# A change to a kernel

A Trainium2 kernel in raw Bass. Each change is traced through the code before it is run; then its result is given, and at the end why.

## The inputs

From the reference program:

~~~python
D_MODEL = 1024
BATCH = 1
SEQ = 1024
DEPTH = 1
CHUNK = 64
N_MIXERS = 3
N_HEADS = 16
HEAD_DIM = D_MODEL // N_HEADS
Q_BLOCK = 128
SG_CHUNK = 128
SG_WIDTH = D_MODEL
SG_GROUPS = 8
SG_GROUP_DIM = SG_WIDTH // SG_GROUPS
CONV_WIDTH = 31
D_FF = 4 * D_MODEL
N_A = (DEPTH + 2) // N_MIXERS
N_B = (DEPTH + 1) // N_MIXERS
N_C = DEPTH // N_MIXERS
EPS = 1e-6
D_MIX = D_MODEL
D_POOL = D_MIX // 4
POOL_WINDOWS = (2, 4, 8, 16)
N_POOL_GROUPS = len(POOL_WINDOWS)
POOL_GROUP = D_POOL // N_POOL_GROUPS
D_RWKV = D_MIX - D_POOL
HEAD_SIZE = 64
N_RWKV_HEADS = D_RWKV // HEAD_SIZE
D_DECAY_LORA = 64
D_AAA_LORA = 64
D_GATE_LORA = 128
D_RWKV_IN = 3 * D_RWKV + D_DECAY_LORA + D_AAA_LORA + D_GATE_LORA
D_IN = D_POOL + D_RWKV_IN
N_GROUPS = 4
EXPERTS_PER_GROUP = 8
N_EXPERTS = N_GROUPS * EXPERTS_PER_GROUP
TOP_K = 2
D_EXPERT = D_MODEL // 4
ROW_BLOCK = 128
LN_EPS = 1e-5
LNX_EPS = 64e-5
DEEPNORM_ALPHA = (2.0 * DEPTH) ** 0.25
DEEPNORM_BETA = (8.0 * DEPTH) ** -0.25
def setup_inputs(seed=0):
    out = dict(first_inputs(seed))
    for name, value in second_inputs(seed + 1).items():
        if name != "x":
            out[name + "_2"] = value
    return out
def setup_inputs(seed=0):
    import zlib
    import numpy as np
    out = dict(_drawn_inputs(seed))
    spreads = {}
    factors = {'norm_mix': 4.219,
     'fox_q_norm': 5.695,
     'fox_k_norm': 6.257,
     'a0_2': 4.622,
     'k_k_2': 23.644,
     'k_a_2': 3.193,
     'lnx_b_2': 28.92,
     'ln1_b_2': 3.768,
     'router_group_b_2': 4.998,
     'router_expert_b_2': 7.635,
     'ln2_b_2': 5.52,
     'w_up_2': 4.148,
     'lnx_g_2': 3.401}
    for name, (base, spread) in spreads.items():
        noise = np.random.default_rng([zlib.crc32(name.encode()), seed]).standard_normal(out[name].shape)
        drawn = base * np.exp(spread * noise) if base else spread * noise
        out[name] = __import__('jax').numpy.asarray(drawn.astype(out[name].dtype))
    for name, factor in factors.items():
        out[name] = (out[name] * factor).astype(out[name].dtype)
    return out
~~~

## The kernel

This version passes the check below. Parts that the changes do not touch are left out, as marked.

~~~python
from contextlib import ExitStack
import concourse.bass as bass
from concourse import mybir
F32 = mybir.dt.float32
BF16 = mybir.dt.bfloat16
I32 = mybir.dt.int32
U32 = mybir.dt.uint32
ALU = mybir.AluOpType
ACT = mybir.ActivationFunctionType
AX = mybir.AxisListType
P = 128
S = 1024
D = 1024
TT = S // P
# ... lines 15 to 20 left out
FT = D_FF // P
# ... lines 22 to 79 left out
def first_columns_of_modulation(nc, dve, bank, cols, modc, finished):
# ... lines 81 to 84 left out
    nc.vector.tensor_tensor(two_rows(modc[:, 0, 1, :]), shift, two_rows(cols[:, bias:bias + KT]), ALU.add).then_inc(finished, 1)
    nc.vector.tensor_tensor(two_rows(modc[:, 0, 0, :]), scale, two_rows(cols[:, bias + KT:bias + 2 * KT]), ALU.add).then_inc(finished, 1)
# ... lines 87 to 90 left out
def modulation_columns(nc, dve, pmod, cols, n, modc, finished):
    bias, norm = KT + 3 * n * KT, KT + (6 + n) * KT
    nc.vector.tensor_tensor(modc[:, n, 1, :], pmod[:, 0:KT], cols[:, bias:bias + KT], ALU.add).then_inc(finished, 1)
    nc.vector.tensor_tensor(modc[:, n, 0, :], pmod[:, KT:2 * KT], cols[:, bias + KT:bias + 2 * KT], ALU.add).then_inc(finished, 1)
# ... lines 95 to 99 left out
def stage_norm_qkv(nc, x, cols1, w_ada, w_f, b_f, w_qkv, qk_gain, main, xres, modc, cols, silu, hT, wf, fb, ss, f_rows, gates, norm, gain, ident):
# ... lines 101 to 107 left out
    PRODUCTS = ("m1", "m2", "m5", "m6", "m7", "m4", "m3")
# ... lines 109 to 113 left out
    with Scope(nc, "qkv") as s:
# ... lines 115 to 160 left out
        with nc.Block() as block:
            @block.sync
            def _(sp):
                sp.dma_start(cols[:], cols1).then_inc(cols_in, 16)
                for t in range(TT):
                    sp.dma_start(xres[:, t, :], x[t * P:(t + 1) * P, :]).then_inc(x_in[t], 16)
# ... lines 167 to 181 left out
            def _(pe):
                def product(c, i, name):
# ... lines 184 to 192 left out
                    if name in ("m5", "m6", "m3", "m7"):
                        pe.wait_ge(tokens, ("m5", "m6", "m7", "m3").index(name) + 1)
                    if name in ("m5", "m6", "m7", "m4"):
                        pe.wait_ge(columns, 4 * c + ("m5", "m6", "m7", "m4").index(name) + 1)
# ... lines 197 to 273 left out
            def _(act):
# ... lines 275 to 289 left out
                nc.scalar.activation(work[:, 0, :], cols[:, 0:KT], ACT.Exp, scale=-1.0).then_inc(silu_exp, 1)
                nc.scalar.activation(st[:, 1, :], cols[:, 0:KT], ACT.Square).then_inc(table_in, 1)
# ... lines 292 to 294 left out
                def square_x(t):
                    act.wait_ge(x_in[t], 16)
                    nc.scalar.activation(xn[:, t, :], xres[:, t, :], ACT.Square, accum_out=sqsum[:, t:t + 1]).then_inc(sq_act, 1)
# ... lines 298 to 300 left out
                def scale_x(t):
                    nc.scalar.activation(xn[:, t, :], xres[:, t, :], ACT.Identity, scale=st[:, 2, t:t + 1]).then_inc(xn_act, 1)
# ... lines 303 to 342 left out
            def _(dve):
# ... lines 344 to 352 left out
                def column_sum(c, n):
# ... lines 354 to 362 left out
                    tt(out, a, b, ALU.subtract).then_inc(columns, 1)
# ... lines 364 to 437 left out
                def scale_x(t):
                    nc.vector.tensor_scalar(xn[:, t, :], xres[:, t, :], st[:, 2, t:t + 1], None, ALU.mult).then_inc(xn_dve, 1)
# ... lines 440 to 444 left out
                tt(silu[:], work[:, 0, :], cols[:, 0:KT], ALU.mult).then_inc(silu_st, 1)
                tt(silu_wide, work[:, 0, :].unsqueeze(2).to_broadcast([P, KT, GW]),
                   cols[:, 0:KT].unsqueeze(2).to_broadcast([P, KT, GW]), ALU.mult).then_inc(silu_st, 1)
# ... lines 448 to 537 left out
def stage_attention(nc, x, xres, qkv, norm, gain, tail, f_rows, w_ada, w_o, silu, ada_acc, ident):
    first = attention_turns()
    with Scope(nc, "att") as s:
# ... lines 541 to 565 left out
        def cols(w, p):
# ... lines 567 to 574 left out
        with nc.Block() as block:
            @block.sync
            def _(sp):
# ... lines 578 to 582 left out
                for p in range(HEAD_PAIRS + 2):
# ... lines 584 to 599 left out
                    sp.dma_start(qkv[:, :, cols(1, p - 2)], w_o[p - 2]).then_inc(wo_in, 16)
                sp.dma_start(xres[:, TT - 2:TT, :], x[(TT - 2) * P:S, :].rearrange("(t p) d -> p t d", p=P)).then_inc(x_back, 16)
# ... lines 602 to 838 left out
QUADS = FT // 4
# ... lines 840 to 849 left out
def finish_pass(nc, dve, C, temp, gate, xres, t0, name, ended, base, copied):
    m1, m3, m4, m5, m6, m7, m2 = (C[i] for i in ("m1", "m3", "m4", "m5", "m6", "m7", "m2"))
    done = [base]
# ... lines 853 to 859 left out
    at11 = step(nc.vector.tensor_tensor(m1, m1, m2, ALU.add))
# ... lines 861 to 873 left out
    for n, half in enumerate(halves):
# ... lines 875 to 877 left out
        scaled = step(nc.vector.tensor_tensor(out, rows_of, gate[:, cs].unsqueeze(1).to_broadcast([P, 2, NB]), ALU.mult))
        dve.wait_ge(ended, scaled)
        for side, to in targets:
            if to == half:
                xs = xres[:, t0 + 2 * side:t0 + 2 * side + 2, cs]
                step(nc.vector.tensor_tensor(xs, xs, out, ALU.add))
    return done[0]
def stage_out_mlp(nc, main, tail, early, w1, w2, w_head, t_rows, hid_rows, x_rows, sub_in, outer_out, within_out, xres, ada_acc, b_ada, cols, modc, gates, ones, ident):
    HK = KT // 2
    HALF_PASSES = len(OUTER)
    PASSES = 2 * HALF_PASSES
    SUBS = 2 * QUADS
    RING = 4
    PRODUCTS = ("m1", "m5", "m6", "m7", "m2", "m4", "m3")
    LAST_READ = {"m5": "c22", "m6": "u2", "m7": "u3", "m2": "c11", "m4": "c21", "m3": "c12"}
    PARTS = ("u2", "u3", "u4", "c22", "c11", "c21", "c12")
    with Scope(nc, "mlp") as s:
# ... lines 895 to 911 left out
        sub = xres[:].rearrange("p t d -> p (t d)")
# ... lines 913 to 919 left out
        for flat, last in ((early[:, 4 * NB:4 * NB + 6 * QB], early[:, 4 * NB + 6 * QB:4 * NB + 7 * QB]),
                           (tail[:, 4 * NB:4 * NB + 6 * QB], gates[:, 0, 0:QB])):
            table = {name: flat[:, n * QB:(n + 1) * QB] for n, name in enumerate(("m1", "m3", "m4", "m5", "m6", "m7"))}
            copies.append({"m2": last, "rows": flat[:, 0:4 * QB], **table})
# ... lines 924 to 926 left out
        OUT = ("m1", "m2", "m5", "m6", "m7", "m4", "m3")
        OUT_PARTS = ("u2", "u3", "u4", "c22", "c21", "c12")
        OUT_READ = {"m2": "c11", "m6": "u2", "m7": "u3", "m5": "c22", "m4": "c21", "m3": "c12"}
# ... lines 930 to 944 left out
        sq_done, var_ok, root, rstd_ok, xn_done, turned, h_taken = (
            s.sem(n) for n in "sq_done var_ok root rstd_ok xn_done turned h_taken".split())
# ... lines 947 to 951 left out
        clamped, parked, sub_made, raw_out = (s.sem(n) for n in "clamped parked sub_made raw_out".split())
        hid_out, hid_in, x_back = ([s.sem(f"{name}{n}") for n in range(2)] for name in ("hid_out", "hid_in", "x_back"))
        in_made, side_made = s.sem("in_made"), s.sem("side_made")
        def out_mm(q, name):
            return out_steps.index((q, name)) + 1
        def out_part_at(q, name):
            return out_parts.index((q, name)) + 1
        def out_row_at(q, name):
            return out_rows.index((q, name)) + 1
        def out_bank(q, name):
            return out_steps.index((q, name)) % 4
# ... lines 963 to 971 left out
        def up_at(n, name):
            return 7 * n + PRODUCTS.index(name) + 1
        def part_at(n, name):
            return 7 * n + PARTS.index(name) + 1
        def square_at(n, name):
            return 4 * n + ("c22", "c11", "c21", "c12").index(name) + 1
        def bank(n, name):
            extra = 0 if n < 2 else min(2 * (n - 1), 8)
            return (7 * n + PRODUCTS.index(name) + extra) % 8
# ... lines 981 to 983 left out
        def last_user(place):
            users = []
            for n in range(2 * FPAIRS):
                users += [(n, name) for name in PRODUCTS]
                if 1 <= n <= 4:
                    users += [("turn", 2 * (n - 1)), ("turn", 2 * (n - 1) + 1)]
            at = users.index(place)
# ... lines 991 to 996 left out
        def quad_done(eng, g, j):
            if j == QUADS - 1:
                eng.wait_ge(whole, 7 * g + 7)
            else:
                eng.wait_ge(down, (QUADS - 1) * g + j + 1)
        def side_at(h, name):
            return 4 * SIDE_AT[name, h] + 4
        def operand(g, i, tok, js):
            name = PASS_NAMES[g]
            if name in ("m1", "m2", "m4"):
                o, t = {"m1": (0, 0), "m2": (1, 0), "m4": (1, 1)}[name]
# ... lines 1008 to 1010 left out
        def operand_there(eng, g):
# ... lines 1012 to 1014 left out
            elif h:
                eng.wait_ge(hid_in[0 if name == "m1" else 1], 16 * QUADS)
# ... lines 1017 to 1026 left out
        for g in range(PASSES):
            ended_at.append(ended_at[-1] + ended_steps(PASS_NAMES[g]))
        with nc.Block() as block:
            @block.sync
            def _(sp):
# ... lines 1032 to 1034 left out
                def down_sums_in(n):
                    g, j = n // QUADS, n % QUADS
# ... lines 1037 to 1045 left out
                    if n >= RING:
                        quad_done(sp, (n - RING) // QUADS, (n - RING) % QUADS)
# ... lines 1048 to 1050 left out
                    sp.wait_ge(side_made, side_at(0, "m7" if o == 0 else "m3"))
                    sp.dma_start(main[:, j, 2 * o * NB:(2 * o + 2) * NB], hid_rows[2 * j + o]).then_inc(hid_in[o], 16)
                for g, off in enumerate((2 * D, 5 * D)):
                    sp.dma_start(brow[:, g, :], b_ada[off:off + D].partition_broadcast(P)).then_inc(brow_in, 16)
                pair_weights(sp, 0)
                for k in range(SUBS):
# ... lines 1057 to 1068 stand in the diff
                        down_sums_in(0)
                        down_sums_in(1)
                hidden_store(2 * FPAIRS - 1)
                down_sums_in(2)
                down_sums_in(3)
                for n in range(RING, PASSES * QUADS):
                    down_sums_in(n)
                    if n in X_BACK_AT:
                        t = X_BACK_AT.index(n)
                        sp.dma_start(xres[:, t, :], x_rows[t * P:(t + 1) * P, :]).then_inc(x_back[2 * t // TT], 16)
                    if 5 * QUADS <= n < 9 * QUADS and n % 2 == 0:
                        hidden_load((n - 5 * QUADS) // (2 * QUADS), (n - 5 * QUADS) // 2 % QUADS)
                    if n == 13 * QUADS + RING - 1:
# ... lines 1082 to 1087 left out
            def _(pe):
# ... lines 1089 to 1093 left out
                def out_product(q, name):
                    at = out_steps.index((q, name))
# ... lines 1096 to 1098 left out
                    if name in ("m5", "m6", "m7", "m3"):
                        pe.wait_ge(out_tokens, 4 * q + ("m5", "m6", "m7", "m3").index(name) + 1)
                    if q == 0 and name in ("m5", "m6", "m7", "m4"):
                        pe.wait_ge(out_cols, ("m5", "m6", "m7", "m4").index(name) + 1)
                    rows, cols_of = {"m1": (main[:, t1, 0:NB], WO11), "m2": (main[:, t1, NB:D], WO21), "m5": (OS1, OT1),
# ... lines 1104 to 1109 left out
                def turn_h(half, c):
                    if c == 0:
                        pe.wait_ge(xn_done, 4 * half + 4)
# ... lines 1113 to 1132 left out
                def bank_free(n, j, name):
                    at = 7 * j + PRODUCTS.index(name)
# ... lines 1135 to 1147 left out
                def up_pair(half, j):
# ... lines 1149 to 1165 left out
                    product(n, j, "m2", raw(0, HK), token(HK, b1))
# ... lines 1167 to 1169 left out
                def down_product(g, j, name):
                    n, batch = QUADS * g + j, j // 4
                    s1, s2, s3, s4 = (inner[batch][:, i, j % 4, :] for i in range(4))
                    lhsT = {"m1": operand(g, 0, 0, j), "m2": operand(g, 1, 0, j), "m3": s4, "m4": operand(g, 1, 1, j),
                            "m5": s1, "m6": s2, "m7": s3}[name]
                    if name == "m1":
                        pe.wait_ge(t_in[n % RING], 16 * (n // RING + 1))
                    if name in ("m5", "m6", "m7", "m3"):
                        pe.wait_ge(in_made, 4 * (2 * g + batch) + ("m5", "m6", "m7", "m3").index(name) + 1)
                    place = IN_PLACE[name]
                    rhs = ring[n % RING][:, 0:14 * P].rearrange("p (c i t) -> p i c t", c=2, i=7)[:, place]
                    last = nc.tensor.matmul(ps[:, PRODUCTS.index(name), 0:QB].rearrange("p (c t) -> p c t", c=2), lhsT=lhsT, rhs=rhs,
                                            start=j == 0, stop=j == QUADS - 1)
                    if j == QUADS - 1:
                        last.then_inc(whole, 1)
                    elif name == "m3":
                        last.then_inc(down, 1)
                def turn_residual(c):
# ... lines 1188 to 1192 left out
                    for j in range(4):
                        last = nc.tensor.transpose(ps[:, 7, j * P:(j + 1) * P], xres[:, j, c * P:(c + 1) * P], ident[:])
                    last.then_inc(x_turned, 1)
                def down_pass(g):
                    operand_there(pe, g)
                    last_pair = 2 * FPAIRS - 1
                    for i, name in enumerate(PRODUCTS):
                        if g:
                            pe.wait_ge(copied, 7 * (g - 1) + i + 1)
                        elif i == 0:
                            pe.wait_ge(part, part_at(last_pair - 1, "c12"))
                        elif i == 1:
# ... lines 1205 to 1220 stand in the diff
                    if (q, name) == (1, "m3"):
                        pe.wait_ge(gate_row, 1)
                        gate_sums(1)
                        column_sums(nc, ada_acc[1:3], ps[:, 6, :], ones).then_inc(mm_mod, 1)
                    if (q, name) == (2, "m3"):
# ... lines 1226 to 1235 left out
                for g in range(PASSES):
                    down_pass(g)
            @block.gpsimd
            def _(pool):
                pool.wait_ge(parked, 16 * TT)
# ... lines 1241 to 1255 left out
                for o in range(7):
                    pool.dma_start(t_rows[o, QUADS - 1, :, 1, 3 * P:7 * P],
                                   sub_all[:, o, 4:8, :].rearrange("p i n -> p (i n)")).then_inc(within_out, 16)
            @block.scalar
            def _(act):
                def squares(t):
                    act.wait_ge(added, out_row_at(t // 2, "c12"))
                    for h in range(2):
                        if t or h:
                            act.wait_ge(sq_done, 2 * t + h)
                        nc.scalar.activation(junk, xres[:, t, h * NB:(h + 1) * NB], ACT.Square,
# ... lines 1267 to 1271 left out
                def scaled_rows(half):
# ... lines 1273 to 1275 left out
                    for t in range(4 * half, 4 * half + 4):
                        nc.scalar.activation(xn[:, t % 4, :], xres[:, t, :], ACT.Identity, scale=st[:, 2, t:t + 1]).then_inc(xn_done, 1)
# ... lines 1278 to 1323 left out
                for g in range(PASSES):
                    if g == PASSES - 1:
# ... lines 1326 to 1330 left out
                    for i in range(7):
                        act.wait_ge(whole, 7 * g + i + 1)
                        nc.scalar.copy(copies[g % 2][PRODUCTS[i]], ps[:, i, 0:QB]).then_inc(copied, 1)
                act.wait_ge(copied, 7 * PASSES)
            @block.vector
            def _(dve):
                def sums_of(n):
                    A11, A12, A21, A22 = (w1s[:, n % 2, k0:k0 + HK, f * P:(f + 1) * P]
                                          for f, k0 in ((0, 0), (0, HK), (1, 0), (1, HK)))
                    S = [sums[n % 2][:, i, :].rearrange("p (k f) -> p k f", k=HK) for i in range(4)]
# ... lines 1341 to 1345 left out
                    yield nc.vector.tensor_tensor(S[1], S[0], A11, ALU.subtract).then_inc(summed, 1)
                    yield nc.vector.tensor_tensor(S[2], A11, A21, ALU.subtract).then_inc(summed, 1)
                    dve.wait_ge(summed, 4 * n + 2)
                    yield nc.vector.tensor_tensor(S[3], A12, S[1], ALU.subtract).then_inc(summed, 1)
                def tokens_of(half):
# ... lines 1351 to 1355 left out
                    yield nc.vector.tensor_tensor(T1, B12, B11, ALU.subtract).then_inc(tokens, 1)
# ... lines 1357 to 1359 left out
                    yield nc.vector.tensor_tensor(T2, B22, T1, ALU.subtract).then_inc(tokens, 1)
                    yield nc.vector.tensor_tensor(B12, B22, B12, ALU.subtract).then_inc(tokens, 1)
# ... lines 1362 to 1364 left out
                    yield nc.vector.tensor_tensor(T4, B21, T2, ALU.subtract).then_inc(tokens, 1)
# ... lines 1366 to 1368 left out
                def sub_sums(s, n):
# ... lines 1370 to 1374 left out
                    if n == 0:
# ... lines 1376 to 1378 left out
                        nc.vector.tensor_tensor(outer[0], sub_12, b11, ALU.subtract).then_inc(sub_made, 1)
                        nc.vector.tensor_tensor(outer[2], b22, sub_12, ALU.subtract).then_inc(sub_made, 1)
                    if n == 1:
                        dve.wait_ge(sub_made, base + 1)
                        nc.vector.tensor_tensor(outer[1], b22, outer[0], ALU.subtract).then_inc(sub_made, 1)
                        dve.wait_ge(sub_made, base + 3)
                        nc.vector.tensor_tensor(outer[3], b21, outer[1], ALU.subtract).then_inc(sub_made, 1)
                    if n == 2:
# ... lines 1387 to 1389 left out
                        nc.vector.tensor_tensor(within[0], x12, x11, ALU.subtract).then_inc(sub_made, 1)
                        nc.vector.tensor_tensor(within[2], x22, x12, ALU.subtract).then_inc(sub_made, 1)
                    if n == 3:
                        dve.wait_ge(sub_made, base + 5)
                        nc.vector.tensor_tensor(within[1], x22, within[0], ALU.subtract).then_inc(sub_made, 1)
                        dve.wait_ge(sub_made, base + 7)
                        nc.vector.tensor_tensor(within[3], x21, within[1], ALU.subtract).then_inc(sub_made, 1)
                def gather(n, j, next_tokens):
# ... lines 1398 to 1422 left out
                    add(n, "c11", corner["c11"], "m2", first_copy)
# ... lines 1424 to 1434 left out
                def inner_sums(g, batch):
# ... lines 1436 to 1446 left out
                    nc.vector.tensor_tensor(s2, s1, x11, ALU.subtract).then_inc(in_made, 1)
                    nc.vector.tensor_tensor(s3, x11, x21, ALU.subtract).then_inc(in_made, 1)
                    dve.wait_ge(in_made, base + 2)
                    nc.vector.tensor_tensor(s4, x12, s2, ALU.subtract).then_inc(in_made, 1)
                def side_sums(g):
# ... lines 1452 to 1457 left out
                    if h:
                        dve.wait_ge(hid_in[0], 16 * QUADS)
                    if (name, h) == ("m5", 1):
                        dve.wait_ge(hid_in[1], 16 * QUADS)
# ... lines 1462 to 1464 left out
                    for a in range(4):
# ... lines 1466 to 1472 left out
                        p, q, op = {"m5": lambda: (A21, A22, ALU.add), "m6": lambda: (old, A11, ALU.subtract),
                                    "m7": lambda: (A11, A21, ALU.subtract), "m3": lambda: (A12, old, ALU.subtract)}[name]()
                        nc.vector.tensor_tensor(out, p, q, op).then_inc(side_made, 1)
                def finish(g):
                    dve.wait_ge(x_back[g // HALF_PASSES], 8 * TT)
                    finish_pass(nc, dve, copies[g % 2], whole_small, gate, xres, 4 * (g // HALF_PASSES), PASS_NAMES[g],
# ... lines 1479 to 1484 left out
                def out_sum_rows(q, n):
# ... lines 1486 to 1492 left out
                    out, a, b, op = ((OS1, A21, A22, ALU.add), (OS2, OS1, A11, ALU.subtract), (A21, A11, A21, ALU.subtract),
                                     (OS4, A12, OS2, ALU.subtract))[n]
                    nc.vector.tensor_tensor(out, a, b, op).then_inc(out_tokens, 1)
                def out_sum_columns(n):
# ... lines 1497 to 1499 left out
                    nc.vector.tensor_tensor(out, a, b, ALU.subtract).then_inc(out_cols, 1)
                def out_take(q, name):
                    n = out_part_at(q, name)
                    source, other = {"c11": ("m2", out_copy[q % 2]), "u2": ("m6", out_copy[q % 2]), "u3": ("m7", out_u(q, 0)),
# ... lines 1504 to 1530 left out
                    nc.vector.tensor_tensor(xres[:, 2 * q + e, cs], xres[:, 2 * q + e, cs], out, ALU.add).then_inc(added, 1)
# ... lines 1532 to 1549 left out
                for q, name in out_parts:
# ... lines 1551 to 1558 left out
                    if (q, name) == (1, "c12"):
# ... lines 1560 to 1564 left out
                        modulation_columns(nc, dve, ps[:, 6, :], cols, 1, modc, finished)
# ... lines 1566 to 1579 left out
                for g in range(PASSES):
# ... lines 1581 to 1583 left out
                    if g + 1 < PASSES:
# ... lines 1585 to 1587 left out
                dve.wait_ge(ended, ended_at[PASSES - 1])
# ... lines 1589 to 1599 left out
class Steps:
    def __init__(self, sem, names):
        self.sem, self.names = sem, names.split()
    def at(self, i, name):
        return i * len(self.names) + self.names.index(name) + 1
# ... lines 1605 to 1607 left out
        self.ws = scope.sb("ws", [P, 3, KT, P])
        self.up = scope.sb("up", [P, 3, P])
        self.gains = scope.sb("gains", [P, PAIRS * P])
        self.cst = scope.sb("cst", [P, 4 + LEVELS + 1, WIN])
        self.head_of = scope.sb("head_of", [P, 2])
        self.keep = scope.sb("keep", [P, 2 * P])
# ... lines 1614 to 1620 stand in the diff
        ic = s.sb("ic", [P, 2, PAD])
        blank = s.sb("blank", [P, D])
        ps = s.ps("ps", [P, 8, NB])
        xT = main[:, :, 2 * D:3 * D]
        last_copies = {name: tail[:, 4 * NB + n * QB:4 * NB + (n + 1) * QB] for n, name in enumerate(("m1", "m3", "m4", "m5", "m6", "m7"))}
        last_copies["m2"], last_copies["rows"] = gate_rows[:, 0, 0:QB], tail[:, 4 * NB:4 * NB + 4 * QB]
        z = main[:, 2:6, 0:PAD + S]
        acc = main[:, 6:8, 0:PAD + S]
        dif = main[:, 0:2, D:2 * D]
        mixed = main[:, 0:2, 0:D]
        c_in, blank_ready, blanked, pre_in = s.sem("c_in"), s.sem("blank_ready"), s.sem("blanked"), s.sem("pre_in")
        mm, copied, cleared, ended = s.sem("mm"), s.sem("copied"), s.sem("cleared"), s.sem("ended")
# ... lines 1633 to 1639 stand in the diff
        with nc.Block() as block:
            @block.sync
            def _(sp):
                sp.dma_start(hc[:], head_cols).then_inc(c_in, 16)
                sp.dma_start(pw[:], pool_w).then_inc(c_in, 16)
                sp.dma_start(ic[:], inv_count).then_inc(c_in, 16)
# ... lines 1646 to 1662 left out
            def _(pe):
                def project(half, n):
                    b = place(half, n)
                    if half and b >= 4:
                        pe.wait_ge(x_taken, KT)
                    at = NB * (1 - half)
                    for k in range(KT):
                        last = nc.tensor.matmul(ps[:, b, :], lhsT=head_block(n, k), rhs=xT[:, k, at:at + NB],
                                                start=(k == 0), stop=(k == KT - 1))
                    last.then_inc(mm, 1)
                def map_pooled(half, n):
                    i = 2 * half + POOLED.index(n)
                    pe.wait_ge(c_in, 48)
                    pe.wait_ge(mapped, i + 1)
# ... lines 1677 to 1683 stand in the diff
                    if c >= 4:
                        pe.wait_ge(x_taken, c - 3)
# ... lines 1686 to 1696 stand in the diff
                    act.wait_ge(mm, place(half, n) + 1)
                    nc.scalar.copy(z[:, n, PAD + half * NB:PAD + (half + 1) * NB], ps[:, place(half, n), :]).then_inc(copied, 1)
                def scale_pooled(half, n):
                    i = 2 * half + POOLED.index(n)
# ... lines 1701 to 1723 stand in the diff
            def _(dve):
                step = [0]
                def done(ins):
                    step[0] += 1
                    ins.then_inc(v, 1)
                    dve.wait_ge(v, step[0])
                def lora_mix(half, n):
                    lo, hi = PAD + half * NB, PAD + (half + 1) * NB
                    cols = slice(half * NB, (half + 1) * NB)
                    dve.wait_ge(copied, place(half, n) + 1)
                    done(nc.vector.tensor_tensor(dif[:, n - 2, cols], z[:, n, lo - 1:hi - 1], z[:, n, lo:hi], ALU.subtract))
                    nc.vector.scalar_tensor_tensor(out=lora_in[:, n - 2, cols], in0=dif[:, n - 2, cols], scalar=hc[:, n - 2:n - 1],
                                                   in1=z[:, n, lo:hi], op0=ALU.mult, op1=ALU.add).then_inc(lora, 1)
                def pool_sums(half, n):
                    hi = PAD + (half + 1) * NB
                    dve.wait_ge(copied, place(half, n) + 1)
                    src, dst, lag, start = z[:, n, :], acc[:, 0, :], 1, PAD + half * (NB - PAD)
                    for level in range(2 + 2 * n):
                        lo = start + (2 * lag - 1) * half
                        last = level == 1 + 2 * n
                        if last:
                            done(nc.vector.tensor_tensor(dst[HS:P, lo:hi], src[HS:P, lo:hi], src[HS:P, lo - lag:hi - lag], ALU.add))
                            done(nc.vector.tensor_copy(dst[0:HS, lo:hi], src[0:HS, lo:hi]))
                        else:
                            done(nc.vector.tensor_tensor(dst[:, lo:hi], src[:, lo:hi], src[:, lo - lag:hi - lag], ALU.add))
                            src, dst, lag = dst, acc[:, (level + 1) % 2, :], 2 * lag
                    first = PAD if half == 0 else 0
                    if half == 0:
                        done(nc.vector.tensor_tensor(src[:, PAD:2 * PAD], dst[:, PAD:2 * PAD], ic[:, n, :], ALU.mult))
                        done(nc.vector.tensor_tensor(dif[:, n, 0:PAD], src[:, PAD:2 * PAD], z[:, n, PAD:2 * PAD], ALU.subtract))
                    lo = half * NB + first
                    nc.vector.scalar_tensor_tensor(out=dif[:, n, lo:(half + 1) * NB], in0=dst[:, PAD + lo:hi],
                                                   scalar=hc[:, 4 + n:5 + n], in1=z[:, n, PAD + lo:hi],
                                                   op0=ALU.mult, op1=ALU.subtract).then_inc(mapped, 1)
                finish_pass(nc, dve, last_copies, None, gate_rows[:, 1, :], xres, 4, "m3", ended, 0, lambda i: None)
                nc.vector.memset(z[:, :, 0:PAD], 0.0).then_inc(cleared, 1)
                nc.vector.memset(acc[:, :, 0:PAD], 0.0).then_inc(cleared, 1)
# ... lines 1761 to 1773 stand in the diff
    NW = UT // WIN
    HALVES = P // WIN
    MID = WIN // 2 - 1
    TOP = LEVELS - 1
    with Scope(nc, "rwkv") as s:
# ... lines 1779 to 1867 left out
        with nc.Block() as block:
            @block.sync
            def _(sp):
# ... lines 1871 to 1881 left out
                for n in range(2):
                    sp.dma_start(lora_in[:, n, :], ln_rows[n].partition_broadcast(P)).then_inc(rows_in, 16)
                sp.wait_ge(rows_in, 32)
            @block.tensor
            def _(pe):
                A_BANK, B_BANK = 6, 7
                def body(q, col, new_pair, prev, win, nxt):
# ... lines 1889 to 1891 left out
                    def decay_and_rate(unit):
# ... lines 1893 to 1896 left out
                        for n in range(2):
                            last = nc.tensor.matmul(ps[:, 4 + n, 0:UT], lhsT=up[heads(n), n, :],
                                                    rhs=lora_in[heads(n), 0, bass.ds(unit % WPAIRS * UT, UT)], start=True, stop=True)
# ... lines 1900 to 1907 left out
                    def project(n, halves):
                        if not nxt:
                            return
                        banks = (A_BANK, 4) if n == 0 else (B_BANK, 1)
                        if 0 in halves:
                            if new_pair:
                                pe.wait_ge(w_in[n], 16 * new_pair)
                            if n == 0:
                                wait(pe, act_a, u, "a")
                            else:
                                wait(pe, act_a, u, "g")
                                if win:
                                    wait(pe, act_w, q, "aw1")
                        for at in halves:
                            k, half = at // 2, at % 2
                            if n and at == 1:
                                wait(pe, dve_a, u, "n2")
                            for m in range(2):
                                last = nc.tensor.matmul(ps[heads(m), banks[half], 0:UT], lhsT=ws[heads(half), n, k, heads(m)],
                                                        rhs=columns(k, heads(half)), start=(k == 0), stop=(k == KT - 1))
                        if 2 * KT - 1 in halves:
                            last.then_inc(pe_a.sem, 1)
# ... lines 1930 to 1946 left out
                    if nxt:
# ... lines 1948 to 1953 left out
                        nc.tensor.matmul(ps[:, B_BANK, UT:2 * UT], lhsT=up[:, 2, :], rhs=lora_in[:, 1, bass.ds(col, UT)],
# ... lines 1955 to 1971 left out
                    def between(l):
                        if l == 1:
                            project(0, range(0, 4))
# ... lines 1975 to 2438 left out
def layer_norm_steps(nc, dve, src, plain, stats, mv, g_row, b_row, n, done, root_ready, rooted, plain_ready):
# ... lines 2440 to 2445 left out
    nc.vector.tensor_scalar(plain, src, mv[:, 0:1], mv[:, 2:3], ALU.subtract, ALU.mult).then_inc(plain_ready, 1)
# ... lines 2447 to 2476 left out
        self.acc = scope.sb("acc", [P, EXPERTS])
        self.lane = lane
def stage_mix_route(nc, ps, mixT, ws, rows, hres, h_dram, w_router, b_router, counts_in, tok_of_row, routing, w_gu, w_d, gu, dn,
# ... lines 2480 to 2484 left out
    with Scope(nc, "mixr") as s:
# ... lines 2486 to 2504 left out
        c_in, g_in = s.sem("c_in"), s.sem("g_in")
# ... lines 2506 to 2512 left out
        acc = routing.acc
# ... lines 2514 to 2518 left out
        with nc.Block() as block:
            @block.sync
            def _(sp):
                sp.dma_start(wr[:], w_router).then_inc(c_in, 16)
                sp.dma_start(br[:], b_router.partition_broadcast(P)).then_inc(c_in, 16)
                sp.dma_start(cnt[:], counts_in.partition_broadcast(P)).then_inc(c_in, 16)
                sp.dma_start(lc[:], ln_cols).then_inc(c_in, 16)
# ... lines 2526 to 2623 left out
            def _(act):
                def take(t):
                    act.wait_ge(turned, t + 1)
                    if t >= 2:
                        act.wait_ge(logit, t - 1)
                    for c in range(2):
                        nc.scalar.copy(hT[:, t % 2, 4 * c:4 * c + 4, :],
                                       ps[:, 4 + c, :].rearrange("p (k t) -> p k t", k=4)).then_inc(taken, 1)
# ... lines 2632 to 2648 left out
            def _(dve):
# ... lines 2650 to 2652 left out
                def done(ins):
                    step[0] += 1
                    ins.then_inc(v, 1)
                    dve.wait_ge(v, step[0])
# ... lines 2657 to 2718 left out
                for t in range(TT):
                    normalise(t)
                    if t == 0:
                        dve.wait_ge(c_in, 64)
# ... lines 2723 to 2737 left out
                tt(soft[:, 0, :], top[:, :, 2], top[:, :, 1], ALU.subtract).then_inc(exp_in, 2)
# ... lines 2739 to 2746 left out
def stage_experts_combine(nc, h_dram, w_gu, w_d, gu, dn, xg, over, tok_of_row, routing, y_dram, room, more_room, spare, rows, diag, hres,
# ... lines 2748 to 2750 left out
    with Scope(nc, "ex") as s:
# ... lines 2752 to 2770 left out
        plist, pg, ph, py = (ps[:, 2 * n:2 * n + 2, :] for n in range(4))
# ... lines 2772 to 2790 left out
        weighed, scaled, summed, added, centre, squared, rooted, inverse, shifted, ready, stored = (s.sem(n) for n in (
# ... lines 2792 to 2799 left out
        with nc.Block() as block:
# ... lines 2801 to 2838 left out
            def _(pool):
                def gather(b, n, index):
                    nc.gpsimd.tensor_copy(idx[:, n, :].unsqueeze(2), tok_of_row[:, :, index]).then_inc(idx_ready, 1)
# ... lines 2842 to 3033 left out
            def _(dve):
# ... lines 3035 to 3061 left out
                def finish(t):
# ... lines 3063 to 3065 left out
                    dve.wait_ge(shifted, t + 1)
# ... lines 3067 to 3069 left out
                def done(ins):
                    steps[0] += 1
                    ins.then_inc(late, 1)
                    dve.wait_ge(late, steps[0])
# ... lines 3074 to 3171 left out
                for t in range(TT):
                    if t in BY_VECTOR:
                        dve.wait_ge(g_in[t], 32)
                        dve.wait_ge(half_blended, BY_VECTOR.index(t) + 1)
                        stt(out=spare[:, t, :], in0=yg(t, 1), scalar=wgt[:, 1, t:t + 1], in1=spare[:, t, :],
                            op0=ALU.mult, op1=ALU.add).then_inc(blended, 1)
                        dve.wait_ge(blended, BY_VECTOR.index(t) + 1)
# ... lines 3179 to 3188 left out
                    nc.vector.scalar_tensor_tensor(out=spare[:, t, :], in0=hres[:, t, :], scalar=mv[:, t, 1:2], in1=rows[:, 0, :],
                                                   op0=ALU.add, op1=ALU.mult).then_inc(shifted, 1)
# ... lines 3191 to 3194 left out
def first_program(nc, A, scope, xres, f_rows, t_rows, hid_rows, x_rows, consts):
# ... lines 3196 to 3199 left out
    cols = scope.sb("cols", [P, 9 * KT])
# ... lines 3201 to 3213 left out
    stage_out_mlp(nc, main, tail, early[:], A["w1"], A["w2"], A["w_head"], t_rows, hid_rows, x_rows, scope.sem("sub_in"), scope.sem("outer_out"), scope.sem("within_out"), xres, ada_acc, A["b_ada"], cols, modc, gates, ones, ident)
# ... lines 3215 to 3318 left out
def kernel(**inputs):
# ... lines 3320 to 3322 left out
    I = {k: np.asarray(v) for k, v in inputs.items()}
# ... lines 3324 to 3335 left out
    x_rows = nc.dram_tensor("x_rows", (S, D), F32, kind="Internal").ap()
    y_rows = nc.dram_tensor("y_rows", (ROWS, D), F32, kind="Internal").ap()
    USED.clear()
    with Scope(nc, "all") as g:
        consts = constants(nc, g)
        xres = g.sb("xres", [P, TT, D])
# ... lines 3342 to 3346 left out
~~~

## The check

Each version is built for the chip and then run in the instruction-level simulator with its race detector on. The run must end, and the outputs must be finite and agree with the reference within bounds. A version can fail by a data race, a semaphore race, a deadlock, NaN or inf, wrong values, a read of memory that it has not written, or a refusal by the build. The simulator fills memory that was never written with NaN and refuses most reads of bytes that still belong to an earlier tile.

## Change 1, to the kernel above

~~~diff
--- before.py
+++ after.py
@@ -1057,12 +1057,13 @@
                     sp.dma_start(t_rows[0:3, k // 2, :, k % 2, 0:3 * P].rearrange("o p n -> p o n"),
                                  w2[k // 2, k % 2, :, 0:3, 1:4, :].rearrange("p o i n -> p o (i n)")).then_inc(raw_out, 16)
                 pair_weights(sp, 1)
-                sp.wait_ge(xn_done, TT)
-                for t in range(TT):
-                    sp.dma_start(x_rows[t * P:(t + 1) * P, :], xres[:, t, :]).then_inc(parked, 16)
                 for n in range(1, 2 * FPAIRS):
                     if n + 1 < 2 * FPAIRS:
                         pair_weights(sp, n + 1)
+                    if n == 1:
+                        sp.wait_ge(xn_done, TT)
+                        for t in range(TT):
+                            sp.dma_start(x_rows[t * P:(t + 1) * P, :], xres[:, t, :]).then_inc(parked, 16)
                     if n > FPAIRS:
                         hidden_store(n - 1)
                     if n == 2 * FPAIRS - 1:
@@ -1205,16 +1206,12 @@
                             pe.wait_ge(taken, last_pair + 1)
                         else:
                             pe.wait_ge(part, part_at(last_pair, LAST_READ[PRODUCTS[i - 1]]))
-                        for j in range(2):
-                            down_product(g, j, name)
-                    for j in range(2, QUADS - 2):
+                        down_product(g, 0, name)
+                    for j in range(1, QUADS):
                         for name in PRODUCTS:
                             down_product(g, j, name)
-                            if g == PASSES - 1 and name in ("m5", "m2"):
+                            if g == PASSES - 1 and 2 <= j < QUADS - 2 and name in ("m5", "m2"):
                                 turn_residual(2 * j - 4 + ("m5", "m2").index(name))
-                    for name in PRODUCTS:
-                        for j in range(QUADS - 2, QUADS):
-                            down_product(g, j, name)
                 gate_sums(0)
                 for q, name in out_steps:
                     out_product(q, name)
@@ -1614,7 +1611,7 @@
 def stage_pool(nc, main, tail, head_cols, pool_w, inv_count, lora_in, gate_rows, xres, y_dram, ident, pre, A):
     PAD = 16
     LORA, POOLED = (3, 2), (1, 0)
-    GROUP_ORDER = LORA + POOLED
+    GROUP_ORDER = (LORA + POOLED, POOLED + LORA)
     with Scope(nc, "pool") as s:
         hc = s.sb("hc", [P, 6])
         pw = s.sb("pw", [P, 2, P])
@@ -1633,7 +1630,7 @@
         x_turned, x_taken, v, mapped, pooled, scaled, lora, bent = (
             s.sem(n) for n in "x_turned x_taken vector_step mapped pooled scaled lora bent".split())
         def place(half, n):
-            return 4 * half + GROUP_ORDER.index(n)
+            return 4 * half + GROUP_ORDER[half].index(n)
         def head_block(n, k):
             at = KT * n + k
             return main[:, 2 + at // 7, HEAD_AT + at % 7 * P:HEAD_AT + (at % 7 + 1) * P]
@@ -1677,7 +1674,7 @@
                     pe.wait_ge(copied, 4)
                     nc.tensor.matmul(ps[:, i, :], lhsT=pw[:, n, :], rhs=dif[:, n, half * NB:(half + 1) * NB],
                                      start=True, stop=True).then_inc(pooled, 1)
-                for n in GROUP_ORDER:
+                for n in GROUP_ORDER[0]:
                     project(0, n)
                 pe.wait_ge(ended, ended_steps("m3"))
                 for c in range(KT):
@@ -1686,11 +1683,14 @@
                     for j in range(4):
                         last = nc.tensor.transpose(ps[:, 4 + c % 4, j * P:(j + 1) * P], xres[:, 4 + j, c * P:(c + 1) * P], ident[:])
                     last.then_inc(x_turned, 1)
-                for n in GROUP_ORDER:
+                for n in POOLED:
                     project(1, n)
-                for half in range(2):
-                    for n in POOLED:
-                        map_pooled(half, n)
+                for n in POOLED:
+                    map_pooled(0, n)
+                project(1, LORA[0])
+                map_pooled(1, POOLED[0])
+                project(1, LORA[1])
+                map_pooled(1, POOLED[1])
             @block.scalar
             def _(act):
                 def take(half, n):
@@ -1701,23 +1701,24 @@
                     act.wait_ge(pooled, i + 1)
                     nc.scalar.activation(mixed[:, n, half * NB:(half + 1) * NB], ps[:, i, :], ACT.Identity,
                                          scale=hc[:, 2 + n:3 + n]).then_inc(scaled, 1)
-                for n in GROUP_ORDER:
+                for n in GROUP_ORDER[0]:
                     take(0, n)
                 for c in range(KT):
                     act.wait_ge(x_turned, c + 1)
                     nc.scalar.copy(xT[:, c, 0:NB], ps[:, 4 + c % 4, :]).then_inc(x_taken, 1)
-                for n in LORA:
+                for n in POOLED:
                     take(1, n)
+                act.wait_ge(c_in, 48)
+                for n in POOLED:
+                    scale_pooled(0, n)
+                take(1, LORA[0])
+                scale_pooled(1, POOLED[0])
+                take(1, LORA[1])
                 act.wait_ge(lora, 3)
                 nc.scalar.activation(lora_in[:, 1, :], lora_in[:, 1, :], ACT.Sigmoid).then_inc(bent, 1)
                 act.wait_ge(lora, 4)
                 nc.scalar.activation(lora_in[0:HS, 0, :], lora_in[0:HS, 0, :], ACT.Tanh).then_inc(bent, 1)
-                for n in POOLED:
-                    take(1, n)
-                act.wait_ge(c_in, 48)
-                for half in range(2):
-                    for n in POOLED:
-                        scale_pooled(half, n)
+                scale_pooled(1, POOLED[1])
                 act.wait_ge(scaled, 4)
                 act.wait_ge(bent, 2)
             @block.vector
@@ -1761,13 +1762,16 @@
                 dve.wait_ge(ended, ended_steps("m3"))
                 dve.wait_ge(cleared, 2)
                 dve.wait_ge(c_in, 48)
+                for n in LORA:
+                    lora_mix(0, n)
+                dve.wait_ge(lora, 2)
                 for half in range(2):
-                    for n in LORA:
-                        lora_mix(half, n)
-                    dve.wait_ge(lora, 2 * half + 2)
                     for n in POOLED:
                         pool_sums(half, n)
                         dve.wait_ge(mapped, 2 * half + POOLED.index(n) + 1)
+                for n in LORA:
+                    lora_mix(1, n)
+                dve.wait_ge(lora, 4)
 def stage_rwkv(nc, ps, main, tail, early, pre, w_rkv, lora_up, ln_rows, lora_in, w_mix, ident):
     UT = 2 * P
     UNITS = PAIRS * WPAIRS
~~~

### Trace

1. The diff, hunk by hunk.
   - a) `stage_out_mlp`, sync queue: the wait `xn_done >= TT` and the eight `x_rows` stores (`parked`) move behind `pair_weights(sp, 2)`.
   - b) `down_pass`: j=0 runs per name, then j=1..7 each run all names. Touches PSUM banks 0..6, `ring`, `down`, `whole`.
   - c) `GROUP_ORDER` becomes a pair of orders, and `place(half, n)` follows it. Touches banks, `mm`, `copied`.
   - d) PE in `stage_pool`: `project(1, .)` and `map_pooled` are interleaved.
   - e) ACT: `take` and `scale_pooled` are interleaved, with `bent` and `lora` between.
   - f) DVE: the order is now lora half 0, pool half 0, pool half 1, lora half 1. Touches `dif`, `z`, `acc`, `lora_in`, `mapped`, `lora`.

2. Hunk a. Each store still follows `sp.wait_ge(xn_done, TT)`, and `parked` still totals 16*TT, which gpsimd awaits. The new dependency is that the stores wait for the slot of pair 2. Can that slot be held by an engine waiting on `parked`? The body of `pair_weights` and the call place of `sub_sums` are left out, so this stays undecided.

3. Hunk b, counts. QUADS = 32/4 = 8. `down` is incremented at m3 for j=0..6, giving 7 per pass, and `quad_done` expects (QUADS-1)*g+j+1. For g=0, j=0 gives 1 and j=6 gives 7. `whole` is incremented at j=7 by each name in `PRODUCTS` order, 7 per pass, and ACT reads bank i after 7*g+i+1. Both match.

4. Hunk b, waits. `m1` is the first name of every j and waits on `t_in`, so the later names of that j have their ring data. j=1 is now entered after every name's bank wait was met at j=0. `in_made` for batch 0 is awaited at j=0..3 and for batch 1 at j=4..7, per name. Each accumulation chain has its own bank: start at j=0, stop at j=7, with nothing else of its own in that bank. `turn_residual` uses bank 7 and is called for j=2..5 with arguments 0..7, as before. No fault appears here.

5. Hunk c by numbers. Half 0: n=3,2,1,0 go to banks 0,1,2,3. Half 1: n=1,0,3,2 go to banks 4,5,6,7. PE issues `project(1,1)`, `project(1,0)`, `project(1,3)`, `project(1,2)`, so `mm` reaches 5,6,7,8, equal to `place + 1`. ACT takes in the same order, so `copied` is 5,6,7,8 too. The counts agree with every `dve.wait_ge(copied, place(half, n) + 1)`.

6. PSUM reuse. `map_pooled` writes bank i=0..3 after `copied >= 4`, so the half 0 takes have read those banks. Half 1 projections into banks 4..7 wait for `x_taken >= KT`, by which time ACT has read every transpose. Banks 0..3 are read by `scale_pooled` after `pooled >= i+1`, and the PE order of maps is i=0,1,2,3. Closed.

7. Is there a cycle? PE `map_pooled(0,1)` needs `mapped >= 1`; DVE needs `copied` up to 3 for it, all from the first four takes. DVE pool half 1 needs `copied` 5 and 6, which ACT gives before any `scale_pooled`. `project(1,3)` follows the two half 0 maps, which need `mapped` 2. `map_pooled(1,1)` needs `mapped` 3, `take(1,2)` needs `mm` 8, and `lora_mix(1,2)` needs `copied` 8. Every wait has an earlier producer, so no deadlock in this stage.

8. Now the buffer `dif`, [P, 2, 1024] in `main[:, 0:2, D:2 * D]`. `lora_mix` writes `dif[:, n - 2, cols]`, so n=3 uses slot 1 and n=2 uses slot 0. `pool_sums` writes `dif[:, n, ...]`, so n=1 uses slot 1 and n=0 uses slot 0. The two families share bytes within a half. In half 0 lora comes first: its scratch is read by DVE itself, `dve.wait_ge(lora, 2)` closes that, and then pool overwrites. PE reads that half in maps i=0,1, and half 1 uses columns 512..1023, so half 0 is safe.

9. Half 1 is reversed. `pool_sums(1, 1)` writes `dif[:, 1, 512:1024]` and sets `mapped` to 3. PE reads those bytes in `map_pooled(1, 1)`: `rhs=dif[:, n, half * NB:(half + 1) * NB]`. Later DVE runs `lora_mix(1, 3)`, whose first instruction writes `dif[:, 1, 512:1024]`. What holds that write until PE has read?

10. The waits before the write are `mapped >= 4`, DVE's own semaphore, and `copied >= 7`. `copied` 7 is `take(1, 3)`, which needs `mm >= 7`, incremented by `project(1, 3)`. PE issues that projection before `map_pooled(1, 1)`. ACT's earlier `scale_pooled(0, .)` waits only reach `pooled >= 2`; the wait for `pooled >= 3` sits in `scale_pooled(1, 1)`, after `take(1, 3)`. So no edge leads from the third pooled matmul to the DVE write. The Trainium skill's architecture overview says engines run in parallel and synchronise only through semaphores.

11. The other slot. `lora_mix(1, 2)` writes `dif[:, 0, 512:1024]` after `copied >= 8`. That take follows `scale_pooled(1, 1)`, so `pooled >= 3` is implied, but `map_pooled(1, 0)` is the fourth and is issued after `project(1, 2)`, whose `mm` 8 releases the take. It too is unordered against the write. DVE never waits on `pooled`, and `lora_mix` is printed whole.

12. ACT's remaining reads hold: Sigmoid on `lora_in[:, 1, :]` follows `lora >= 3` (n=3 done in both halves), and Tanh on slot 0 follows `lora >= 4`. `mixed` lies in columns 0..1023 of `main`, apart from `dif`.

13. Weighing. The missing order on `dif` columns 512..1023 follows wholly from printed lines and holds on every schedule as an unordered read and write of SBUF, whether or not the values come out changed. The slot question of step 2 cannot be shown to fail. The forecast is a data race: PE's read in `map_pooled(1, 1)` against DVE's write in `lora_mix(1, 3)`.

Verdict before the run: it fails with a data race (chance of passing: 4 in 100).

### Result

The version failed with a data race.

~~~text
RaceCondition: Single-core race (core 0)
WRITE(all_main) without proper synchronization with prior op READ(all_main) which is PE instruction #4325, but this WRITE is only synchronized with PE instructions through #4324.
Prior Instruction I-14060 :  PE Matmult wait:S[pool_copied]>=4 out=[dt.float32@pool_ps_set+1024:[[4096, 128], [1, 512]]] in=[dt.float32@all_main_set+4608:[[24576, 128], [1, 512]], dt.float32@pool_pw_set+128:[[256, 128], [1, 128]]] start_tensor_calc=True stop_tensor_calc=True tile_size=(128, 128) tile_position=(0, 0)  update:S[pool_pooled]++1
Current Instruction I-14206 : DVE TensorTensor wait:S[pool_copied]>=7 out=[dt.float32@all_main_set+4608:[[24576, 128], [1, 512]]] in=[dt.float32@all_main_set+15887:[[24576, 128], [1, 512]], dt.float32@all_main_set+15888:[[24576, 128], [1, 512]]] op=AluOpType.subtract  update:S[pool_vector_step]++1
~~~

## Trying a fix

Steps 9 and 10 found this: PE #4325, the third pooled matmul in `map_pooled(1, 1)`, reads at 4608, slot 1 column 512 of `dif`; I-14206 is the first write of `lora_mix(1, 3)`, released by `copied >= 7`. Step 11 names the twin in slot 0.

~~~diff
--- before.py
+++ after.py
@@ -1771,4 +1771,5 @@
                         dve.wait_ge(mapped, 2 * half + POOLED.index(n) + 1)
                 for n in LORA:
+                    dve.wait_ge(pooled, LORA.index(n) + 3)
                     lora_mix(1, n)
                 dve.wait_ge(lora, 4)
~~~

`pooled >= 3` precedes the slot 1 write and `pooled >= 4` the slot 0 write, so both reads are complete first. Neither matmul needs `lora`; they need `mapped` 3 and 4, which DVE gives before these waits, and takes that precede ACT's `lora` waits. No cycle arises. The remaining risk is a later fault that the message hid; the left-out body of `pair_weights` weighs less, since the run likely passed that stage. Chance of passing: 90 in 100.

The patched version passed the check.

The pass confirms that the missing order on `dif` was the fault that stopped the run; the patched version was not run on a chip. The patch cures it: `pooled` 3 guards slot 1 and `pooled` 4 guards slot 0. It gives up the overlap of each half 1 `lora_mix` with the map that reads its slot, and keeps every hunk. The wait for slot 0 was not tested alone, and neither were hunks a and b.

## Why change 1 failed

The rule that decides it: engines are ordered only through semaphores (the Trainium skill's architecture overview). A count raised by an instruction issued before a read says nothing of that read. Before the change, half 1 of `lora_mix` ran ahead of `pool_sums(1, n)`, and that order protected the bytes.

On a chip the overwrite is possible, but the matmul directly follows the projection while the write also waits for an ACT copy, so whether it would strike is not run.

The trace in hindsight. Steps 9 and 10 decided it, and they hold.

Step 11's second race, on `dif[:, 0, 512:1024]`, is not in the message. It rests on the printed lines, and the patched version orders it with `pooled` 4. Step 2 rested on left-out lines of `pair_weights`; the run reaching the pool stage, and the pass with that hunk kept, settle it for the simulator only.

To carry over. When a reorder swaps two users of one scratch buffer, list which other engine reads the first user's result and find the wait by which the second writer knows that read is complete; a semaphore raised by an instruction issued just before the read does not cover it.
